# A change to a kernel

A Trainium2 kernel in raw Bass. Each change is traced through the code before it is run; then its result is given, and at the end why.

## The inputs

From the reference program:

~~~python
D_MODEL = 1024
BATCH = 1
SEQ = 512
DEPTH = 1
GRID_W = 64
CTX_LEN = 256
N_MIXERS = 2
N_A_LAYERS = (DEPTH + N_MIXERS - 1) // N_MIXERS
N_B_LAYERS = DEPTH // N_MIXERS
POOL_WINDOWS = (2, 4, 8, 16)
POOL_GROUPS = 4
POOL_GROUP_DIM = D_MODEL // POOL_GROUPS
NA_HEADS = 16
NA_HEAD_DIM = D_MODEL // NA_HEADS
WIN_H = 8
WIN_W = 16
COL_BAND = 2 * WIN_W
D_FF = 2816
CONV_W = 3
ADA_CHUNKS = 6
EPS = 1e-6
NEG_INF = -1e30
DEPTH_2 = 2
CHUNK = 64
Q_BLOCK = 128
N_HEADS = 16
HEAD_DIM = 64
D_ATT = N_HEADS * HEAD_DIM
SSM_GROUP = 16
D_SSM = D_MODEL
N_GROUPS = D_SSM // SSM_GROUP
STATE = 64
_FF_RAW = -(-8 * D_MODEL // 3)
D_FF_2 = -(-_FF_RAW // 256) * 256
N_FOX = (DEPTH_2 + 1) // 2
N_S5 = DEPTH_2 // 2
DT_MIN = 1e-3
DT_MAX = 1e-1
_drawn_inputs = setup_inputs
def setup_inputs(seed=0):
    out = dict(first_inputs(seed))
    for name, value in second_inputs(seed + 1).items():
        if name != "x":
            out[name + "_2"] = value
    return out
def setup_inputs(seed=0):
    import zlib
    import numpy as np
    out = dict(_drawn_inputs(seed))
    spreads = {}
    factors = {'ffn_conv_b': 3.846,
     'fox_q_gain_2': 4.061,
     'fox_k_gain_2': 4.102,
     's5_lam_re_2': 200.0,
     'mix_post_gain_2': 2.757,
     'ffn_post_gain_2': 3.717,
     's5_log_dt_2': 37.28,
     's5_lam_im_2': 34.456,
     's5_b_re_2': 48.048,
     's5_b_im_2': 48.224,
     's5_c_re_2': 48.864,
     's5_c_im_2': 48.12}
    for name, (base, spread) in spreads.items():
        noise = np.random.default_rng([zlib.crc32(name.encode()), seed]).standard_normal(out[name].shape)
        drawn = base * np.exp(spread * noise) if base else spread * noise
        out[name] = jnp.asarray(drawn.astype(out[name].dtype))
    for name, factor in factors.items():
        out[name] = (out[name] * factor).astype(out[name].dtype)
    return out
~~~

## The kernel

This version passes the check below. Parts that the changes do not touch are left out, as marked.

~~~python
from contextlib import ExitStack
import numpy as np
import concourse.bass as bass
from concourse import mybir
P = 128
F32 = mybir.dt.float32
F32R = mybir.dt.float32r
BF16 = mybir.dt.bfloat16
ALU = mybir.AluOpType
ACT = mybir.ActivationFunctionType
D = 1024
T = 512
TB = T // P
KT = D // P
# ... lines 15 to 28 left out
BLK = 8
NBLK = T // BLK
# ... lines 31 to 40 stand in the diff
        "ffn_pre_0", "ffn_pre_1", "ffn_post_0", "ffn_post_1", "s5_d"]
VCOL = {name: KT * i for i, name in enumerate(VECS)}
# ... lines 43 to 64 left out
S_GLU = S_S5I + KT
# ... lines 66 to 70 left out
def landed_table():
    total, table = [0] * RING, []
    for n in range(SLOTS):
        parts = 1
        for first in (S_DN1, S_DN2, S_DN3):
            if first <= n < first + DNS and (n - first) % HALF_DN == SPLIT_PAIR:
                parts = 2
        total[n % RING] += 16 * parts
# ... lines 79 to 85 stand in the diff
TABLE_SLOT = [4 * t for t in range(4)]
class Tally:
    def __init__(self, eng, sem):
        self.eng, self.sem, self.n = eng, sem, 0
    def add(self, ins):
        ins.then_inc(self.sem, 1)
        self.n += 1
    def settle(self):
        self.eng.wait_ge(self.sem, self.n)
def build(nc, dram, out):
    with ExitStack() as ctx:
# ... lines 97 to 104 left out
        def sb(name, shape, dt=F32):
            return at(name, shape, dt, region(int(np.prod(shape)) * (2 if dt == BF16 else 4) // 4))
        def sem(name):
            return ctx.enter_context(nc.semaphore(name))
        xt = sb("xt", [TB, D])
        h_at = region(2 * KT * T)
        hh = at("hh", [KT, T], F32R, h_at)
        hl = at("hl", [KT, T], F32R, h_at + 4 * KT * T)
# ... lines 113 to 153 left out
        NPW = BLK + 1
        pw_re = sb("pw_re", [PAIRS, NPW])
        pw_im = sb("pw_im", [PAIRS, NPW])
        pwn_im = sb("pwn_im", [PAIRS, NPW])
        pwr_re = sb("pwr_re", [PAIRS, BLK])
# ... lines 159 to 165 stand in the diff
        def in_hid(name, shape, dt, col):
            assert col + int(np.prod(shape)) <= HT * 2 * T, name
            return at(name, shape, dt, hid_at + 4 * col)
# ... lines 169 to 187 left out
        s5s = in_hid("s5s", [20, PAIRS], F32, 13 * D)
# ... lines 189 to 218 left out
        QW = NPW * CH
        KPAD = (BLK - 1) * CH
        KW = KPAD + P
# ... lines 222 to 226 left out
        q_tab = in_h("q_tab", [2, 4, QW], F32, 4 * D)
        prod = in_h("prod", [4, QW], F32, 4 * D + 8 * QW)
        prod_b = in_h("prod_b", [PAIRS, CH], F32, 4 * D + 8 * QW)
        btc = in_h("btc", [2, 4, CH], F32, 4 * D + 12 * QW)
# ... lines 231 to 253 stand in the diff
        c_in = sem("c_in")
        rc_zero = sem("rc_zero")
# ... lines 256 to 325 left out
        q_out = sem("q_out")
        w1_out = sem("w1_out")
        k_out = sem("k_out")
# ... lines 329 to 349 left out
        pth_done = sem("pth_done")
        pt_done = sem("pt_done")
# ... lines 352 to 366 stand in the diff
        out_half = sem("out_half")
        ye_done = sem("ye_done")
        yh_done = sem("yh_done")
        y_done = sem("y_done")
        sig_done = sem("sig_done")
# ... lines 372 to 379 left out
        def rows(g):
            return slice(STATE * (g % 2), STATE * (g % 2) + STATE)
        def by_half(g):
            return 4 * (g % 2) + g // 2
# ... lines 384 to 393 left out
        def h_view(h, q, b, half):
            tiles = h[:, 4 * half:4 * half + 4, :]
            if q == 3:
                return tiles.rearrange("p k (s j) -> p k s j", s=BLK)[:, :, :, CH * b:CH * b + CH]
            return tiles[:, :, P * b:P * b + P]
        def t_view(src, q):
# ... lines 400 to 405 stand in the diff
            return y.rearrange("p (s j) -> p s j", s=BLK)
        @block.sync
        def _(sp):
# ... lines 409 to 411 left out
            def load_fm(n, src):
                ring_free(n)
                sp.dma_start(raw[:, n % RING, :], src).then_inc(raw_full[n % RING], 16)
# ... lines 415 to 443 left out
            def load_gains(q):
                if POST[q]:
                    sp.wait_ge(yb_done, 4 * q)
                    sp.dma_start(gpost[:, :], gain_row(POST[q])).then_inc(gain_in, 16)
                if PRE[q]:
                    sp.wait_ge(h_tok, 8 * q)
                    sp.dma_start(gpre[:, :], gain_row(PRE[q])).then_inc(gain_in, 16)
            sp.dma_start(csil[:, :], dram["c"].to_broadcast([P, D])).then_inc(c_in, 16)
# ... lines 452 to 455 left out
            sp.dma_start(rcnt[:, :, PAD:PAD + T], dram["rcnt"].unsqueeze(0).to_broadcast([P, 4, T])).then_inc(rcnt_in, 16)
# ... lines 457 to 465 left out
            for k, name in enumerate(("s5_lam_re", "s5_lam_im")):
                sp.dma_start(s5s[:, k, :], dram[name]).then_inc(s5_small, 16)
            for h in range(2):
                sp.dma_start(s5s[STATE * h:STATE * h + STATE, 2, :],
                             dram["s5_log_dt"][h:h + 1, :].to_broadcast([STATE, PAIRS])).then_inc(s5_small, 16)
            for g in range(8):
                sp.dma_start(d16[0:CH, g, :], dram["vec"][CH * g:CH * g + CH, vcols("s5_d")]).then_inc(s5_small, 16)
# ... lines 473 to 483 left out
            def tables_at(idx, first, t0):
                for t in range(4):
# ... lines 486 to 497 stand in the diff
            def down_loads(first, dn, t0=None):
# ... lines 499 to 508 left out
            for idx in range(1, KT):
                load_pairs(S_V, idx, v_src[2])
                if idx == RING - 1:
                    sp.wait_ge(wf_zero, 1)
                    for c in range(0, P, 2 * HEADS):
                        sp.dma_start(wf_raw[:, :, c:c + HEADS], dram["fox_f"]).then_inc(wf_in, 16)
# ... lines 515 to 525 stand in the diff
                    load_gains(3)
# ... lines 527 to 529 left out
            def w1_load(i):
                if i >= 2:
# ... lines 532 to 548 stand in the diff
            def u_read(i):
                sp.wait_ge(u_out, 16 * (i + 1))
                if i >= 2:
                    sp.wait_ge(st_mm, i - 1)
                sp.dma_start(ub[:, i, :].rearrange("p (g j) -> p g j", g=8),
# ... lines 554 to 560 stand in the diff
                    sp.wait_ge(yh_done, i - 3)
                src = y_dram[i].rearrange("(s c) (g j) -> g c s j", c=CH, g=8)
                for g in range(8):
                    sp.dma_start(yfm[CH * g:CH * g + CH, i, :].rearrange("c (s j) -> c s j", s=BLK), src[g])\
                      .then_inc(y_in[i % 4], 16)
# ... lines 566 to 598 stand in the diff
                load_pairs(S_S5O, idx, dram["s5_w"][2 * KT:3 * KT])
# ... lines 600 to 610 left out
        def _(act):
            own = Tally(act, act_own)
            def hi(n):
                if n >= SLOTS:
                    return
                act.wait_ge(raw_full[n % RING], RAW_LANDED[n])
                if n < S_UP1:
                    act.wait_ge(pool_ws, n + 1)
                act.activation(w_hi[:, n % RING, :], raw[:, n % RING, :], ACT.Copy).then_inc(hi_done, 1)
# ... lines 620 to 622 left out
            def bc_copy(i, dst, b0):
                act.wait_ge(bc_mm, i + 1)
                for h in range(2):
                    act.activation(dst[:, HALF * h:HALF * h + HALF], bank[b0 + h][:, :], ACT.Copy).then_inc(bc_done, 1)
# ... lines 627 to 633 left out
            def evict_h(q, b):
                for h in range(2):
                    act.wait_ge(t_mm, 8 * q + 2 * b + h + 1)
                    src = bank_a(q, 2 * (b % 2) + h)[:, :]
                    act.activation(h_view(hh, q, b, h), t_view(src, q), ACT.Copy).then_inc(hh_done, 1)
            def boundary(q, first):
                for b in range(TB):
# ... lines 641 to 655 left out
                    if b == 3:
                        hi(first + 1)
                    if b:
# ... lines 659 to 665 stand in the diff
                                           accum_out=ss_x[:, b:b + 1]))
# ... lines 667 to 674 left out
            def out_half(q, b):
                act.wait_ge(t_mm, 8 * q + 2 * b + 1)
                src = bank_a(q, 2 * (b % 2))[:, :]
                act.activation(of[:, 0:4, P * b:P * b + P], src.rearrange("p (k t) -> p k t", k=4), ACT.Copy)\
                   .then_inc(of_act, 1)
            def conv_up(first, f, base):
                for j in range(HT):
# ... lines 682 to 694 left out
                    act.activation(scr[:, 1, :], scr[:, 0, :], ACT.Gelu_apprx_tanh).then_inc(act_done, 1)
# ... lines 696 to 704 left out
            def store_tables(i, b0):
                flat = "p a b -> p (a b)"
# ... lines 707 to 713 stand in the diff
                for t in range(2):
                    act.activation(kt[0:CH, 4 * t:4 * t + 4, KPAD:KW],
# ... lines 716 to 733 left out
            def s5_small_functions(part):
                if part == 1:
                    act.wait_ge(s5_small, 16 * 12)
                    act.activation(s5s[:, 3, :], s5s[:, 2, :], ACT.Exp).then_inc(s5_act, 1)
                if part == 2:
                    act.wait_ge(s5_par, 1)
                    act.activation(s5s[:, 6, :], s5s[:, 4, :], ACT.Exp).then_inc(s5_act, 1)
                if part == 3:
                    act.wait_ge(s5_par, 2)
                    act.activation(s5s[:, 9, :], s5s[:, 7, :], ACT.Sin).then_inc(s5_act, 1)
                    act.activation(s5s[:, 10, :], s5s[:, 8, :], ACT.Sin).then_inc(s5_act, 1)
            def startup():
# ... lines 746 to 755 left out
                act.activation(vec_t[0:ADA_B, :], bank[0][0:ADA_B, 0:P], ACT.Copy).then_inc(vec_done, 1)
# ... lines 757 to 797 left out
            def values_out(f, n):
                act.wait_ge(slot_mm, n + 1)
                for b in range(TB):
                    src = (bank_a(1, b) if f == 0 else bank_b(1, b))[:, :].rearrange("p (j c) -> p j c", j=4)
                    act.activation(vo_hi[:, 4 * f + 1:4 * f + 5, P * b:P * b + P], src, ACT.Copy).then_inc(vv_hi, 1)
            def fox():
# ... lines 804 to 819 left out
                for i in range(-1, KT):
# ... lines 821 to 842 left out
                    if nxt is not None:
# ... lines 844 to 853 left out
                        act.activation(gsig[:, nxt % 2, :], bank[0][:, :], ACT.Sigmoid).then_inc(g_done, 1)
# ... lines 855 to 860 left out
                hi(S_UP2)
                boundary(2, S_UP2)
# ... lines 863 to 906 stand in the diff
                    hi(S_GLU + m + 5)
# ... lines 908 to 923 left out
        def _(dve):
            own = Tally(dve, dve_own)
            def lo(n):
                if n >= SLOTS:
                    return
                dve.wait_ge(hi_done, n + 1)
                dve.tensor_tensor(w_lo[:, n % RING, :], raw[:, n % RING, :], w_hi[:, n % RING, :].bitcast(F32),
                                  ALU.subtract).then_inc(lo_done, 1)
            def tt(out_, a, b, op):
                own.add(dve.tensor_tensor(out_, a, b, op))
                own.settle()
            def ts(out_, a, s1, s2, op0, op1=None):
                own.add(dve.tensor_scalar(out_, a, s1, s2, op0) if op1 is None else
                        dve.tensor_scalar(out_, a, s1, s2, op0, op1))
                own.settle()
# ... lines 939 to 947 left out
            def low_h(q, b):
                for h in range(2):
                    dve.wait_ge(hh_done, 8 * q + 2 * b + h + 1)
                    src = bank_a(q, 2 * (b % 2) + h)[:, :]
                    dve.tensor_tensor(h_view(hl, q, b, h), t_view(src, q), h_view(hh, q, b, h).bitcast(F32),
                                      ALU.subtract).then_inc(hl_done, 1)
            def out_half(q, b):
                dve.wait_ge(t_mm, 8 * q + 2 * b + 2)
                src = bank_a(q, 2 * (b % 2) + 1)[:, :]
# ... lines 957 to 1022 left out
            def diagonal(dst, cols):
                shape = [P, KT, P]
# ... lines 1025 to 1081 left out
            def start_tables(t0):
                dve.wait_ge(slot_mm, S_DN1 if t0 == 0 else S_DN2)
                own.add(dve.memset(kt[0:CH, :, 0:KPAD], 0.0))
                if t0 == 0:
# ... lines 1086 to 1092 stand in the diff
                for part, other, op in ((0, 1, ALU.subtract), (1, 0, ALU.add)):
                    own.add(dve.tensor_tensor(bt[:, part, :, :], zr, b_raw[:, part, :, :], ALU.mult))
# ... lines 1095 to 1117 stand in the diff
                    dve.wait_ge(rt_mm, i)
                    dve.wait_ge(q_out, 16 * i)
# ... lines 1120 to 1127 left out
                dve.sem_inc(r_done, 1)
# ... lines 1129 to 1133 left out
                dve.sem_inc(q_done, 1)
            def skip_taps(i):
                shape = [CH, 2, 4, CH]
# ... lines 1137 to 1226 left out
            def fox():
# ... lines 1228 to 1281 left out
                for idx in range(5, KT):
                    lo(S_FO + idx)
# ... lines 1284 to 1314 stand in the diff
                z = sg[:, m % 2, :]
                own.add(dve.tensor_tensor(by_block(z), by_block(z), by_place(yfm[:, m, :]), ALU.mult))
                own.settle()
                own.add(dve.tensor_copy(z_hi[:, m, :], z))
# ... lines 1319 to 1330 stand in the diff
                for idx in range(5, KT):
                    lo(S_S5O + idx)
# ... lines 1333 to 1335 left out
            def startup():
# ... lines 1337 to 1343 left out
                dve.sem_inc(consts, 1)
# ... lines 1345 to 1363 left out
                dve.tensor_tensor(band_lo[:, :, :, :], band_f[:, :, :, :], band_hi[:, :, :, :].bitcast(F32),
                                  ALU.subtract).then_inc(bandl_done, 1)
# ... lines 1366 to 1414 left out
        def _(pool):
            own = Tally(pool, pool_own)
            def tt(out_, a, b, op):
                own.add(pool.tensor_tensor(out_, a, b, op))
                own.settle()
            def ts(out_, a, s1, s2, op0, op1=None):
                own.add(pool.tensor_scalar(out_, a, s1, s2, op0) if op1 is None else
                        pool.tensor_scalar(out_, a, s1, s2, op0, op1))
                own.settle()
# ... lines 1424 to 1428 left out
            pool.sem_inc(ident_done, 1)
# ... lines 1430 to 1436 left out
            pool.sem_inc(ident_done, 1)
            pool.wait_ge(rcnt_in, 16)
            for v, blk in enumerate((0, 1, 3)):
# ... lines 1440 to 1447 left out
                    own.settle()
# ... lines 1449 to 1454 stand in the diff
                pool.wait_ge(s5_act, 1)
                tt(v(4), lam_re, dt, ALU.mult)
                pool.sem_inc(s5_par, 1)
# ... lines 1458 to 1468 left out
                ts(v(8), v(12), -1.0, float(np.pi / 2), ALU.mult, ALU.add)
                pool.sem_inc(s5_par, 1)
# ... lines 1471 to 1476 stand in the diff
                    n = dst.stop - dst.start
                    m_re = pw_re[:, :, mul:mul + 1].to_broadcast([P, PAIRS, n])
                    m_im = pw_im[:, :, mul:mul + 1].to_broadcast([P, PAIRS, n])
                    t1 = s5t[:, 0, 0:PAIRS * n].rearrange("p (a b) -> p a b", b=n)
                    t2 = s5t[:, 1, 0:PAIRS * n].rearrange("p (a b) -> p a b", b=n)
# ... lines 1482 to 1499 left out
                tt(v(13), v(11), lam_im, ALU.mult)
                tt(v(12), v(12), v(13), ALU.subtract)
# ... lines 1502 to 1507 stand in the diff
        @block.tensor
        def _(pe):
# ... lines 1510 to 1513 left out
            def fm_part(n, dst, rh, rl, k0, k1):
                s = n % RING
                for k in range(k0, k1):
                    mm = passes(dst, w_hi[:, s, P * k:P * k + P], w_lo[:, s, P * k:P * k + P], rh[:, k, :], rl[:, k, :],
                                k == 0, k == KT - 1)
                return mm
            def fm_slot(n, dst, rh, rl):
                pe.wait_ge(lo_done, n + 1)
                fm_part(n, dst, rh, rl, 0, KT).then_inc(slot_mm, 1)
            def tm_part(n, k, b, dst, ah, al, first, last):
# ... lines 1524 to 1526 left out
                cols = slice(P * b, P * b + P)
                return passes(dst, ah[:, cols], al[:, cols], wh, wl, first, last)
            def transpose_block(q, b):
                for h in range(2):
# ... lines 1531 to 1543 left out
                    for k in range(4):
                        cols = slice(P * (4 * h + k), P * (4 * h + k) + P)
                        src = xt[:, b, cols] if q == LAST else htok[:, b % 2, cols]
# ... lines 1547 to 1841 left out
            def states(i):
                p = i % 2
# ... lines 1844 to 1850 stand in the diff
                        mm = pe.matmul(bank[6 + p][rows(g), c:c + NBLK], w1[:, p, t, g // 2, rows(g)],
# ... lines 1852 to 1887 stand in the diff
                first_slot(3, S_S5I, bank[4][:, :])
                for i in range(1, KT):
                    if i >= 2:
                        pe.wait_ge(ut_done, i - 1)
# ... lines 1892 to 1911 stand in the diff
                for m in range(RING, KT):
                    glu_part([m], 0, KT)
                for idx in range(4):
                    n = S_S5O + idx
                    pe.wait_ge(lo_done, n + 1)
                    pe.wait_ge(sig_done, 4)
# ... lines 1918 to 1923 left out
                pe.wait_ge(sig_done, KT)
# ... lines 1925 to 2005 left out
~~~

## The check

Each version is built for the chip and then run in the instruction-level simulator with its race detector on. The run must end, and the outputs must be finite and agree with the reference within bounds. A version can fail by a data race, a semaphore race, a deadlock, NaN or inf, wrong values, a read of memory that it has not written, or a refusal by the build. The simulator fills memory that was never written with NaN and refuses most reads of bytes that still belong to an earlier tile.

## Change 1, to the kernel above

~~~diff
--- before.py
+++ after.py
@@ -31,10 +31,8 @@
 CH = 16
 GROUPS = D // CH
 PAIRS = GROUPS // 2
-HPAIRS = PAIRS // 2
 STATE = 64
-LEVELS = 3
-Q2S = 3
+TABS = 4
 HALF = T
 VECS = ["mix_pre_g", "mix_post_g", "ffn_pre_g", "ffn_post_g", "pool_scale",
         "mix_pre_0", "mix_pre_1", "mix_post_0", "mix_post_1",
@@ -79,7 +77,7 @@
         table.append(total[n % RING])
     return table
 RAW_LANDED = landed_table()
-BANK_B = [0, 0, 4, 4, 4, 4]
+BANK_B = [0, 0, 4, 4, 0, 0]
 POST = [None, None, "mix_post_0", "ffn_post_0", "mix_post_1", "ffn_post_1"]
 PRE = [None, "mix_pre_0", "ffn_pre_0", "mix_pre_1", "ffn_pre_1", None]
 LAST = 5
@@ -159,7 +157,10 @@
         pwr_im = sb("pwr_im", [PAIRS, BLK])
         z_re = sb("z_re", [PAIRS])
         z_im = sb("z_im", [PAIRS])
-        factors = sb("factors", [LEVELS + 1, 3, PAIRS])
+        turn8 = sb("turn8", [2, PAIRS])
+        mag8 = sb("mag8", [PAIRS])
+        turn_new = sb("turn_new", [2, 2, NBLK])
+        turn_t = sb("turn_t", [2, 2, NBLK // 2])
         d16 = sb("d16", [8, KT])
         selcol = sb("selcol", [HEADS])
         junk = sb("junk", [2, HALF], BF16)
@@ -231,23 +232,26 @@
         kt = in_h("kt", [8, KW], F32, 4 * D + 12 * QW + 8 * CH)
         dd = in_h("dd", [8, CH], F32, 4 * D + 12 * QW + 8 * CH + 8 * KW)
         us = in_hid("us", [KT, T], F32, 0)
+        ye = in_hid("ye", [KT, T], F32, 0)
         yfm = in_hid("yfm", [KT, T], F32, 0)
         ub = in_hid("ub", [KT, T], F32, 4 * D)
         z_hi = in_hid("z_hi", [KT, T], F32R, 4 * D)
-        xs = in_hid("xs", [2, 2, HPAIRS, NBLK], F32, 8 * D)
+        xs = in_hid("xs", [4, 2, 4, NBLK], F32, 8 * D)
+        turn = in_hid("turn", [2, 2, 4 * NBLK], F32, 10 * D)
+        t_same = in_hid("t_same", [2, 4 * NBLK], F32, 11 * D)
+        t_cross = in_hid("t_cross", [2, 4 * NBLK], F32, 11 * D + T)
         z_lo = in_hid("z_lo", [KT, T], F32R, 8 * D)
         w1 = in_hid("w1", [2, 2, 4, P], F32, 12 * D)
-        ye = in_hid("ye", [4, T], F32, 12 * D)
-        w3 = in_hid("w3", [2, 8, P], F32, 14 * D)
-        q2 = in_hid("q2", [Q2S, 2, 4, QW], F32, 16 * D)
-        terms = in_hid("terms", [2, 2, HPAIRS, NBLK // 2], F32, 16 * D + Q2S * 8 * QW)
+        w3 = in_hid("w3", [TABS, 8, P], F32, 14 * D)
         sg = in_hid("sg", [2, T], F32, 14 * D)
+        q2 = in_hid("q2", [TABS, 2, 4, P], F32, 18 * D)
         gain_dram = nc.dram_tensor("gain_scratch", (ADA_B, P), F32, kind="Internal").ap()
         w1_dram = nc.dram_tensor("w1_scratch", (KT, P, 8 * P), F32, kind="Internal").ap()
-        k_dram = nc.dram_tensor("k_scratch", (KT, CH, 8, KW), F32, kind="Internal").ap()
+        w3_dram = nc.dram_tensor("w3_scratch", (KT, P, 8, P), F32, kind="Internal").ap()
+        turn_dram = nc.dram_tensor("turn_scratch", (KT, P, 2, 4, NBLK), F32, kind="Internal").ap()
         u_dram = nc.dram_tensor("u_scratch", (KT, P, T), F32, kind="Internal").ap()
         y_dram = nc.dram_tensor("y_scratch", (KT, P, T), F32, kind="Internal").ap()
-        q_dram = nc.dram_tensor("q_scratch", (KT, P, 8 * QW), F32, kind="Internal").ap()
+        q_dram = nc.dram_tensor("q_scratch", (KT, P, 8, P), F32, kind="Internal").ap()
         bank = [ctx.enter_context(nc.psum_tensor(f"bank{i}", [P, T], F32)) for i in range(8)]
         small_in = sem("small_in")
         x_in = sem("x_in")
@@ -352,15 +356,18 @@
         pv_mm = sem("pv_mm")
         o_done = sem("o_done")
         w1_in = [sem("w1_in0"), sem("w1_in1")]
-        w3_in = [sem("w3_in0"), sem("w3_in1")]
-        q2_in = [sem(f"q2_in{p}") for p in range(Q2S)]
+        w3_in = [sem(f"w3_in{p}") for p in range(TABS)]
+        q2_in = [sem(f"q2_in{p}") for p in range(TABS)]
+        turn_in = [sem("turn_in0"), sem("turn_in1")]
+        turn_new_done = sem("turn_new_done")
+        turn_out = sem("turn_out")
+        rotated = sem("rotated")
         ub_in = [sem(f"ub_in{i}") for i in range(2)]
         u_out = sem("u_out")
         y_out = sem("y_out")
         y_in = [sem(f"y_in{i}") for i in range(4)]
         ut_done = sem("ut_done")
         st_mm = sem("st_mm")
-        xs_done = sem("xs_done")
         rec_done = sem("rec_done")
         w3_mm = sem("w3_mm")
         out_mm = sem("out_mm")
@@ -400,6 +407,8 @@
             if q == 3:
                 return src.rearrange("p (k j s) -> p k s j", k=4, s=BLK)
             return src.rearrange("p (k t) -> p k t", k=4)
+        def glu_bank(m):
+            return bank[(m + 4) % 8]
         def by_block(y):
             return y.rearrange("p (j s) -> p s j", s=BLK)
         def by_place(y):
@@ -486,12 +495,15 @@
                     i = t0 + t
                     if idx == TABLE_SLOT[t] + 6:
                         sp.wait_ge(q_done, i + 1)
-                        sp.dma_start(q_dram[i], q_tab[:, :, :, :].rearrange("p a b c -> p (a b c)")).then_inc(q_out, 16)
+                        sp.dma_start(q_dram[i], q_tab[:, :, :, CH:QW].rearrange("p a b c -> p (a b) c")).then_inc(q_out, 16)
                     if idx == TABLE_SLOT[t] + 10:
                         sp.wait_ge(w1_done, 2 * i + 2)
                         sp.dma_start(w1_dram[i], w1_new[:, :, :, :].rearrange("p a b c -> p (a b c)")).then_inc(w1_out, 16)
                         sp.wait_ge(kd_done, i + 1)
-                        sp.dma_start(k_dram[i], kt[0:CH, :, :]).then_inc(k_out, 16)
+                        rows_of = w3_dram[i].rearrange("(c s) g m -> s c g m", s=BLK)
+                        for s in range(BLK):
+                            at_s = KPAD - CH * s
+                            sp.dma_start(rows_of[s], kt[0:CH, :, at_s:at_s + P]).then_inc(k_out, 16)
             def load_s5_matrices():
                 sp.dma_start(b_raw[:, :, :, :], dram["s5_b"]).then_inc(s5_big, 16)
                 sp.dma_start(cc[:, :, :, :], dram["s5_c"]).then_inc(s5_big, 16)
@@ -515,11 +527,19 @@
                         sp.dma_start(bf_col[c:c + HEADS, :], dram["fox_bf"]).then_inc(wf_in, 16)
                 if idx == RING + 1:
                     load_gains(2)
+            def turn_store(n):
+                if n % 2 == 0:
+                    k = n // 2
+                    sp.wait_ge(turn_new_done, k + 1)
+                    sp.dma_start(turn_dram[k // 2][:, :, 2 * (k % 2):2 * (k % 2) + 2, :], turn_new[:, :, :, :])\
+                      .then_inc(turn_out, 16)
             for j in range(KT):
                 for t, part in enumerate((0, 1, 3)):
                     load_fm(S_QKG + 3 * j + t, dram["fox_in"][4 * j + part])
+                    turn_store(3 * j + t)
             for idx in range(KT):
                 load_pairs(S_FO, idx, dram["fox_out"])
+                turn_store(3 * KT + idx)
             for n in range(UPS):
                 load_fm(S_UP2 + n, dram["up2"][n])
                 if n == RING + 1:
@@ -532,17 +552,20 @@
                     sp.wait_ge(st_mm, i - 1)
                 sp.dma_start(w1[:, i % 2, :, :, :].rearrange("p a b c -> p (a b c)"), w1_dram[i])\
                   .then_inc(w1_in[i % 2], 16)
+            def turn_load(i):
+                if i >= 2:
+                    sp.wait_ge(rec_done, i - 1)
+                sp.dma_start(turn[:, i % 2, :, :].rearrange("p t c -> p (t c)"),
+                             turn_dram[i].rearrange("p t r j -> p (t r j)")).then_inc(turn_in[i % 2], 16)
             def w3_load(i):
-                if i >= 2:
-                    sp.wait_ge(w3_mm, i - 1)
-                for s in range(BLK):
-                    sp.dma_start(w3[s::BLK, i % 2, :, :], k_dram[i][:, :, KPAD - CH * s:KPAD - CH * s + P])\
-                      .then_inc(w3_in[i % 2], 16)
+                if i >= TABS:
+                    sp.wait_ge(w3_mm, i - TABS + 1)
+                sp.dma_start(w3[:, i % TABS, :, :], w3_dram[i]).then_inc(w3_in[i % TABS], 16)
             def q2_load(i):
-                if i >= Q2S:
-                    sp.wait_ge(out_mm, i - Q2S + 1)
-                sp.dma_start(q2[:, i % Q2S, :, :, :].rearrange("p a b c -> p (a b c)"), q_dram[i])\
-                  .then_inc(q2_in[i % Q2S], 16)
+                if i >= TABS:
+                    sp.wait_ge(out_mm, i - TABS + 1)
+                sp.dma_start(q2[:, i % TABS, :, :, :].rearrange("p a b c -> p (a b) c"), q_dram[i])\
+                  .then_inc(q2_in[i % TABS], 16)
             def u_write(i):
                 sp.wait_ge(ut_done, i + 1)
                 sp.dma_start(u_dram[i], us[:, i, :]).then_inc(u_out, 16)
@@ -554,7 +577,7 @@
                              u_dram[i].rearrange("(g c) (s j) -> (c s) g j", c=CH, s=BLK)).then_inc(ub_in[i % 2], 16)
             def y_write(i):
                 sp.wait_ge(ye_done, i + 1)
-                sp.dma_start(y_dram[i], ye[:, i % 4, :]).then_inc(y_out, 16)
+                sp.dma_start(y_dram[i], ye[:, i, :]).then_inc(y_out, 16)
             def y_read(i):
                 sp.wait_ge(y_out, 16 * (i + 1))
                 if i >= 4:
@@ -566,33 +589,46 @@
             for idx in range(1, RING):
                 load_fm(S_S5I + idx, dram["s5_w"][idx])
             sp.wait_ge(slot_mm, S_S5I)
-            sp.wait_ge(k_out, 16 * KT)
+            sp.wait_ge(k_out, 16 * BLK * KT)
+            sp.wait_ge(turn_out, 16 * PAIRS // 2)
             sp.wait_ge(w1_out, 16 * KT)
             sp.wait_ge(q_out, 16 * KT)
             for i in range(2):
                 w1_load(i)
-                w3_load(i)
+                turn_load(i)
             for i in range(KT):
                 load_fm(S_S5I + RING + i, dram["s5_w"][RING + i])
                 u_write(i)
-                if 2 <= i < 6:
+                if i % 2 == 0:
+                    w3_load(i // 2)
+                else:
+                    q2_load(i // 2)
+                u_read(i)
+                if i >= 2:
                     w1_load(i)
-                    w3_load(i)
-                u_read(i)
-                if i == 2:
-                    load_gains(4)
+                    turn_load(i)
                 if i == 5:
-                    w1_load(6)
-                if i in (3, 4, 6):
-                    q2_load((3, 4, 6).index(i))
-            w1_load(7)
+                    y_write(0)
+                    y_write(1)
+                    y_read(0)
+                    y_read(1)
+            w3_load(4)
+            w3_load(5)
+            q2_load(4)
+            y_write(2)
+            y_write(3)
+            y_read(2)
+            y_read(3)
             w3_load(6)
             w3_load(7)
-            for i in range(KT):
+            for i in range(5, KT):
+                q2_load(i)
+            load_gains(4)
+            for i in (4, 6):
                 y_write(i)
-                if i + Q2S < KT:
-                    q2_load(i + Q2S)
+                y_write(i + 1)
                 y_read(i)
+                y_read(i + 1)
             for m in range(RING, KT):
                 load_fm(S_GLU + m, dram["s5_w"][KT + m])
             for idx in range(KT):
@@ -659,7 +695,7 @@
                         if b == 1 and q in (1, 3):
                             act.wait_ge(w1_out, 16 * 4 * (q // 2 + 1))
                             act.wait_ge(q_out, 16 * 4 * (q // 2 + 1))
-                            act.wait_ge(k_out, 16 * 4 * (q // 2 + 1))
+                            act.wait_ge(k_out, 16 * BLK * 4 * (q // 2 + 1))
                         evict_h(q, b - 1)
                     act.wait_ge(x_done, TB * q + b + 1)
                     own.add(act.activation(junk_h[:, :], xt[:, b, :], ACT.Square, scale=1 / 32,
@@ -707,7 +743,7 @@
                 act.wait_ge(rt_mm, i + 1)
                 if i % 4:
                     act.wait_ge(w1_out, 16 * i)
-                    act.wait_ge(k_out, 16 * i)
+                    act.wait_ge(k_out, 16 * BLK * i)
                 for t in range(2):
                     act.activation(w1_new[:, t, :, :].rearrange(flat), bank[b0 + t][:, :], ACT.Copy).then_inc(w1_done, 1)
                 act.wait_ge(k_mm, i + 1)
@@ -863,44 +899,40 @@
             def evict_u(i):
                 act.wait_ge(slot_mm, S_S5I + i + 1)
                 act.activation(us[:, i, :], bank[4 + i % 2][:, :], ACT.Copy).then_inc(ut_done, 1)
-            def evict_states(i):
-                act.wait_ge(st_mm, i + 1)
-                dst = xs[:, i // 4, :, 4 * (i % 4):4 * (i % 4) + 4, :].rearrange("p t r j -> p t (r j)")
-                act.activation(dst, bank[6 + i % 2][:, :].rearrange("p (t c) -> p t c", t=2), ACT.Copy).then_inc(xs_done, 1)
             def gelu(i):
                 act.wait_ge(out_mm, i + 1)
-                if i >= 4:
-                    act.wait_ge(y_out, 16 * (i - 3))
-                act.activation(ye[:, i % 4, :], bank[i][:, :], ACT.Gelu_apprx_tanh).then_inc(ye_done, 1)
+                act.wait_ge(u_out, 16 * (i + 1))
+                act.activation(ye[:, i, :], bank[i % 4][:, :], ACT.Gelu_apprx_tanh).then_inc(ye_done, 1)
             def high_y(i):
                 act.wait_ge(y_in[i % 4], 16 * BLK * (i // 4 + 1))
                 act.activation(hh[:, i, :], yfm[:, i, :], ACT.Copy).then_inc(yh_done, 1)
-            def half_out(i0):
-                gelu(i0)
-                gelu(i0 + 1)
-                high_y(i0)
-                gelu(i0 + 2)
-                high_y(i0 + 1)
-                gelu(i0 + 3)
-                high_y(i0 + 2)
-                high_y(i0 + 3)
             def gate(m):
                 act.wait_ge(slot_mm, S_GLU + m + 1)
                 if m >= 2:
                     act.wait_ge(z_done, m - 1)
-                act.activation(by_block(sg[:, m % 2, :]), by_place(bank[m][:, :]), ACT.Sigmoid).then_inc(sig_done, 1)
+                act.activation(by_block(sg[:, m % 2, :]), by_place(glu_bank(m)[:, :]), ACT.Sigmoid).then_inc(sig_done, 1)
             def s5():
-                for i in range(KT):
+                for i in range(6):
                     hi(S_S5I + i + LEAD)
                     evict_u(i)
-                    if i >= 2:
-                        evict_states(i - 2)
-                evict_states(KT - 2)
+                gelu(0)
+                gelu(1)
+                hi(S_GLU + 1)
+                evict_u(6)
+                hi(S_GLU + 2)
+                high_y(0)
+                high_y(1)
+                evict_u(7)
                 hi(S_GLU + 3)
-                evict_states(KT - 1)
+                gelu(2)
+                gelu(3)
                 hi(S_GLU + 4)
-                half_out(0)
-                half_out(4)
+                high_y(2)
+                high_y(3)
+                for i in range(4, KT):
+                    gelu(i)
+                for i in range(4, KT):
+                    high_y(i)
                 prime(ACT.Sigmoid)
                 for m in range(KT):
                     gate(m)
@@ -1086,7 +1118,6 @@
                     dve.wait_ge(s5_par, 3)
                     own.add(dve.tensor_copy(pwr_re[:, :, :], pw_re[:, :, 0:BLK][:, :, ::-1]))
                     own.add(dve.tensor_copy(pwr_im[:, :, :], pw_im[:, :, 0:BLK][:, :, ::-1]))
-                    scan_factors()
                 dve.wait_ge(s5_big, 32 if t0 == 0 else 64)
                 zr = z_re[:, :].unsqueeze(2).to_broadcast([P, PAIRS, CH])
                 zi = z_im[:, :].unsqueeze(2).to_broadcast([P, PAIRS, CH])
@@ -1095,23 +1126,6 @@
                     own.add(dve.tensor_tensor(prod_b[:, :, :], zi, b_raw[:, other, :, :], ALU.mult))
                     own.settle()
                     tt(bt[:, part, :, :], bt[:, part, :, :], prod_b[:, :, :], op)
-            def scan_factors():
-                def fac(e, part):
-                    return factors[:, e, part, :]
-                own.add(dve.tensor_copy(fac(0, 0), pw_re[:, :, BLK]))
-                own.add(dve.tensor_copy(fac(0, 1), pwn_im[:, :, BLK]))
-                own.add(dve.tensor_copy(fac(0, 2), pw_im[:, :, BLK]))
-                own.settle()
-                for e in range(1, LEVELS + 1):
-                    before = fac(e - 1, 0), fac(e - 1, 2)
-                    own.add(dve.tensor_tensor(fac(e, 0), before[0], before[0], ALU.mult))
-                    own.add(dve.tensor_tensor(fac(e, 1), before[1], before[1], ALU.mult))
-                    own.add(dve.tensor_tensor(fac(e, 2), before[0], before[1], ALU.mult))
-                    own.settle()
-                    tt(fac(e, 0), fac(e, 0), fac(e, 1), ALU.subtract)
-                    own.add(dve.tensor_scalar(fac(e, 1), fac(e, 2), -2.0, None, ALU.mult))
-                    own.settle()
-                    ts(fac(e, 2), fac(e, 2), 2.0, None, ALU.mult)
             def tables(i):
                 if i % 4:
                     dve.wait_ge(k_mm, i)
@@ -1284,31 +1298,36 @@
                 early_half(2)
                 lo(S_UP2)
                 boundary(2, S_UP2)
-            def mac(half, first, step, n, e):
-                def at_blocks(j):
-                    return xs[:, half, :, :, j:j + (n - 1) * step + 1:step]
-                hs = slice(HPAIRS * half, HPAIRS * half + HPAIRS)
-                now, before = at_blocks(first), at_blocks(first - 2 ** e)
-                real, cross = terms[:, 0, :, :, 0:n], terms[:, 1, :, :, 0:n]
-                f0 = factors[:, e, 0, hs].unsqueeze(1).unsqueeze(3).to_broadcast([P, 2, HPAIRS, n])
-                own.add(dve.tensor_tensor(real, f0, before, ALU.mult))
+            def recurrence(i):
+                p, x = i % 2, xs[:, i % 4, :, :, :].rearrange("p t r j -> p t (r j)")
+                b = bank[6 + p][:, :].rearrange("p (t c) -> p t c", t=2)
+                shape = [P, 2, 4 * NBLK]
+                cos = turn[:, p, 0, :].unsqueeze(1).to_broadcast(shape)
+                sin = turn[:, p, 1, :].unsqueeze(1).to_broadcast(shape)
+                same, cross = t_same[:, :, :], t_cross[:, :, :]
+                dve.wait_ge(st_mm, i + 1)
+                dve.wait_ge(turn_in[p], 16 * (i // 2 + 1))
+                own.add(dve.tensor_tensor(same, b, cos, ALU.mult))
+                own.add(dve.tensor_tensor(cross, b[:, ::-1, :], sin, ALU.mult))
+                own.settle()
+                dve.sem_inc(rotated, 1)
+                own.add(dve.tensor_tensor(same[:, 0, :], same[:, 0, :], cross[:, 0, :], ALU.add))
+                own.add(dve.tensor_tensor(same[:, 1, :], same[:, 1, :], cross[:, 1, :], ALU.subtract))
+                own.settle()
                 for t in range(2):
-                    f = factors[:, e, 1 + t, hs].unsqueeze(2).to_broadcast([P, HPAIRS, n])
-                    own.add(dve.tensor_tensor(cross[:, t, :, :], f, before[:, 1 - t, :, :], ALU.mult))
-                own.settle()
-                tt(real, real, cross, ALU.add)
-                tt(now, now, real, ALU.add)
-            def recurrence(half):
-                dve.wait_ge(xs_done, 4 * half + 4)
-                for e in range(LEVELS):
-                    mac(half, 2 ** (e + 1) - 1, 2 ** (e + 1), NBLK >> (e + 1), e)
-                    if half == 0 and e:
-                        lo(S_GLU + e)
-                top_step = 2 ** LEVELS
-                for j in range(2 * top_step - 1, NBLK, top_step):
-                    mac(half, j, top_step, 1, LEVELS)
-                for e in reversed(range(LEVELS)):
-                    mac(half, 3 * 2 ** e - 1, 2 ** (e + 1), (NBLK >> (e + 1)) - 1, e)
+                    for r in range(4):
+                        cols = slice(NBLK * r, NBLK * r + NBLK)
+                        decay = mag8[:, 4 * i + r:4 * i + r + 1].to_broadcast([P, NBLK])
+                        own.add(dve.tensor_tensor_scan(cross[:, t, cols], decay, same[:, t, cols], 0.0, ALU.mult, ALU.add))
+                own.settle()
+                if i >= 4:
+                    dve.wait_ge(out_mm, i - 3)
+                own.add(dve.tensor_tensor(same, cross, cos, ALU.mult))
+                own.add(dve.tensor_tensor(x, cross[:, ::-1, :], sin, ALU.mult))
+                own.settle()
+                own.add(dve.tensor_tensor(x[:, 0, :], same[:, 0, :], x[:, 0, :], ALU.subtract))
+                own.add(dve.tensor_tensor(x[:, 1, :], same[:, 1, :], x[:, 1, :], ALU.add))
+                own.settle()
                 dve.sem_inc(rec_done, 1)
             def gate(m):
                 dve.wait_ge(sig_done, m + 1)
@@ -1319,12 +1338,14 @@
                 own.settle()
                 dve.tensor_tensor(z_lo[:, m, :], z, z_hi[:, m, :].bitcast(F32), ALU.subtract).then_inc(z_done, 1)
             def s5():
-                for i in range(6):
+                for i in range(KT):
                     lo(S_S5I + i + LEAD)
-                recurrence(0)
+                    if i >= 2:
+                        recurrence(i - 2)
                 lo(S_GLU + 3)
-                recurrence(1)
+                recurrence(KT - 2)
                 lo(S_GLU + 4)
+                recurrence(KT - 1)
                 for m in range(KT):
                     gate(m)
                     lo(S_GLU + m + 5)
@@ -1449,6 +1470,50 @@
                 inner = band_f[:, v, :, PAD:PAD + P]
                 tt(inner, inner, ident[:, :].unsqueeze(1).to_broadcast([P, 4, P]), ALU.subtract)
             pool.sem_inc(band_done, 1)
+            def unit_turn():
+                v = lambda k: s5s[:, k, :]
+                tt(mag8[:, :], v(6), v(6), ALU.mult)
+                tt(v(11), v(10), v(10), ALU.mult)
+                tt(v(12), v(9), v(9), ALU.mult)
+                tt(v(13), v(10), v(9), ALU.mult)
+                for e in range(3):
+                    if e:
+                        tt(mag8[:, :], mag8[:, :], mag8[:, :], ALU.mult)
+                        tt(v(11), turn8[:, 0, :], turn8[:, 0, :], ALU.mult)
+                        tt(v(12), turn8[:, 1, :], turn8[:, 1, :], ALU.mult)
+                        tt(v(13), turn8[:, 0, :], turn8[:, 1, :], ALU.mult)
+                    tt(turn8[:, 0, :], v(11), v(12), ALU.subtract)
+                    ts(turn8[:, 1, :], v(13), 2.0, None, ALU.mult)
+                tt(v(11), turn8[:, 0, :], turn8[:, 0, :], ALU.mult)
+                tt(v(12), turn8[:, 1, :], turn8[:, 1, :], ALU.mult)
+                tt(v(11), v(11), v(12), ALU.add)
+                ts(v(11), v(11), -0.5, 1.5, ALU.mult, ALU.add)
+                for t in range(2):
+                    tt(turn8[:, t, :], turn8[:, t, :], v(11), ALU.mult)
+            def turn_tables(k):
+                pairs = slice(2 * k, 2 * k + 2)
+                re, im = turn_new[:, 0, :, :], turn_new[:, 1, :, :]
+                if k:
+                    pool.wait_ge(turn_out, 16 * k)
+                own.add(pool.memset(re[:, :, 0:1], 1.0))
+                own.add(pool.memset(im[:, :, 0:1], 0.0))
+                own.add(pool.tensor_copy(re[:, :, 1], turn8[:, 0, pairs]))
+                own.add(pool.tensor_copy(im[:, :, 1], turn8[:, 1, pairs]))
+                own.settle()
+                for e in range(6):
+                    n = 2 ** e
+                    last = min(2 * n + 1, NBLK)
+                    src, dst, w = slice(1, last - n), slice(n + 1, last), last - n - 1
+                    m_re = re[:, :, n:n + 1].to_broadcast([P, 2, w])
+                    m_im = im[:, :, n:n + 1].to_broadcast([P, 2, w])
+                    t1, t2 = turn_t[:, 0, :, 0:w], turn_t[:, 1, :, 0:w]
+                    own.add(pool.tensor_tensor(t1, re[:, :, src], m_re, ALU.mult))
+                    tt(t2, im[:, :, src], m_im, ALU.mult)
+                    tt(re[:, :, dst], t1, t2, ALU.subtract)
+                    own.add(pool.tensor_tensor(t1, re[:, :, src], m_im, ALU.mult))
+                    tt(t2, im[:, :, src], m_re, ALU.mult)
+                    tt(im[:, :, dst], t1, t2, ALU.add)
+                pool.sem_inc(turn_new_done, 1)
             def s5_parameters():
                 v = lambda k: s5s[:, k, :]
                 lam_re, lam_im, dt = v(0), v(1), v(3)
@@ -1471,6 +1536,7 @@
                 pool.wait_ge(s5_act, 4)
                 own.add(pool.memset(pw_re[:, :, 0:1], 1.0))
                 own.add(pool.memset(pw_im[:, :, 0:1], 0.0))
+                unit_turn()
                 tt(pw_re[:, :, 1], v(6), v(10), ALU.mult)
                 tt(pw_im[:, :, 1], v(6), v(9), ALU.mult)
                 def power(dst, src, mul):
@@ -1502,6 +1568,8 @@
                 tt(z_im[:, :], v(12), v(14), ALU.mult)
                 pool.sem_inc(s5_par, 1)
             s5_parameters()
+            for k in range(PAIRS // 2):
+                turn_tables(k)
             for i in range(KT):
                 pool.wait_ge(yh_done, i + 1)
                 pool.tensor_tensor(hl[:, i, :], yfm[:, i, :], hh[:, i, :].bitcast(F32), ALU.subtract).then_inc(y_done, 1)
@@ -1844,7 +1912,7 @@
                 pe.wait_ge(ub_in[i % 2], 16 * (i // 2 + 1))
                 pe.wait_ge(w1_in[p], 16 * (i // 2 + 1))
                 if i >= 2:
-                    pe.wait_ge(xs_done, i - 1)
+                    pe.wait_ge(rotated, i - 1)
                 for g in range(8):
                     for t in range(2):
                         c = 4 * NBLK * t + NBLK * (g // 2)
@@ -1852,36 +1920,42 @@
                                        ub[:, i, NBLK * g:NBLK * g + NBLK], start=True, stop=True)
                 mm.then_inc(st_mm, 1)
             def inside(i):
-                p = i % 2
-                pe.wait_ge(w3_in[p], 16 * BLK * (i // 2 + 1))
-                if i in (4, 5):
-                    pe.wait_ge(ut_done, i + 3)
-                if i >= 6:
-                    pe.wait_ge(xs_done, i + 1)
+                p = i % TABS
+                pe.wait_ge(w3_in[p], 16 * (i // TABS + 1))
+                if i >= 4:
+                    pe.wait_ge(ye_done, i - 3)
                 for g in range(8):
-                    mm = pe.matmul(bank[i][:, NBLK * g:NBLK * g + NBLK], w3[:, p, by_half(g), :],
+                    mm = pe.matmul(bank[i % 4][:, NBLK * g:NBLK * g + NBLK], w3[:, p, by_half(g), :],
                                    ub[:, i, NBLK * g:NBLK * g + NBLK], start=g == 0, stop=False, skip_group_check=True)
                 mm.then_inc(w3_mm, 1)
-            def across(i):
-                p = i % Q2S
-                pe.wait_ge(rec_done, i // 4 + 1)
-                pe.wait_ge(q2_in[p], 16 * (i // Q2S + 1))
-                for h in range(2):
-                    for g in range(h, 8, 2):
+            def across_one(i, g, t):
+                return pe.matmul(bank[i % 4][:, NBLK * g + 1:NBLK * g + NBLK], q2[rows(g), i % TABS, t, g // 2, :],
+                                 xs[rows(g), i % 4, t, g // 2, 0:NBLK - 1],
+                                 start=False, stop=g >= 6 and t == 1, skip_group_check=True)
+            def across_two(i):
+                for j in (i, i + 1):
+                    pe.wait_ge(q2_in[j % TABS], 16 * (j // TABS + 1))
+                pe.wait_ge(rec_done, i + 2)
+                for swap in range(2):
+                    for r4 in range(4):
                         for t in range(2):
-                            mm = pe.matmul(bank[i][:, NBLK * g + 1:NBLK * g + NBLK], q2[rows(g), p, t, g // 2, CH:QW],
-                                           xs[rows(g), i // 4, t, 4 * (i % 4) + g // 2, 0:NBLK - 1],
-                                           start=False, stop=g == 7 and t == 1, skip_group_check=True)
+                            across_one(i + swap, 2 * r4, t)
+                            mm = across_one(i + 1 - swap, 2 * r4 + 1, t)
                     mm.then_inc(out_half, 1)
-                    pe.wait_ge(out_half, 2 * i + h + 1)
-                pe.sem_inc(out_mm, 1)
+                    pe.wait_ge(out_half, i + swap + 1)
+                pe.sem_inc(out_mm, 2)
             def glu_part(ms, k0, k1):
                 pe.wait_ge(y_done, k1)
                 for m in ms:
                     if k0 == 0:
                         pe.wait_ge(lo_done, S_GLU + m + 1)
-                        pe.wait_ge(ye_done, m + 1)
-                    mm = fm_part(S_GLU + m, bank[m][:, :], hh, hl, k0, k1)
+                        if m < 2:
+                            pe.wait_ge(ut_done, 7 + m)
+                        elif m < 4:
+                            pe.wait_ge(rotated, 5 + m)
+                        else:
+                            pe.wait_ge(ye_done, m + 1)
+                    mm = fm_part(S_GLU + m, glu_bank(m)[:, :], hh, hl, k0, k1)
                     if k1 == KT:
                         mm.then_inc(slot_mm, 1)
             def s5():
@@ -1892,20 +1966,23 @@
                     fm_slot(S_S5I + i, bank[4 + i % 2][:, :], hh, hl)
                     if i >= 2:
                         states(i - 2)
-                        if i < 6:
-                            inside(i - 2)
-                states(KT - 2)
+                    if i in (4, 6):
+                        inside(i - 4)
+                        inside(i - 3)
+                    if i in (5, 7):
+                        across_two(i - 5)
+                states(6)
+                glu_part([0, 1], 0, 2)
+                states(7)
                 inside(4)
                 inside(5)
-                states(KT - 1)
+                glu_part([2], 0, 2)
+                glu_part([0, 1, 2], 2, 4)
                 inside(6)
                 inside(7)
-                for i in range(4):
-                    across(i)
-                glu_part(range(4), 0, 2)
-                glu_part(range(4), 2, 4)
-                for i in range(4, KT):
-                    across(i)
+                across_two(4)
+                glu_part([3], 0, 4)
+                across_two(6)
                 glu_part(range(4), 4, 6)
                 glu_part([4], 0, 6)
                 glu_part(range(RING), 6, KT)
~~~

### Trace

1. Hunks in order.
- Constants: `TABS = 4`; `BANK_B` entries 4 and 5 become 0; scan constants go.
- Buffers: `turn8`, `mag8`, `turn_new`, `turn_t`, `turn`, `t_same`, `t_cross` are new; `ye` moves to column 0 with 8 slots; `xs`, `w3`, `q2` are re-laid; `w3_dram` and `turn_dram` replace `k_dram`.
- Semaphores: `turn_in`, `turn_new_done`, `turn_out`, `rotated` are added; `xs_done` goes.
- `glu_bank(m)` is bank `(m + 4) % 8`.
- Sync queue: `w3_dram` stores in 8 pieces, `turn_store`, `turn_load`, a new s5 order with `y_write` in pairs.
- Scalar: `gelu`, `gate` and the s5 order, with `high_y` moved up.
- Vector: `recurrence(i)` rotates and scans.
- Pool: `unit_turn`, `turn_tables`.
- Tensor: `states`, `inside`, `across_two`, `glu_part` and their order.

2. Space in the hidden region. `_FF_RAW` is 2731 and the width 2816, so 22 tiles of 128 and 22·1024 = 22528 columns if `HT` is that. `q2` takes 18·1024 + 4·2·4·128 = 22528, which meets `<=`. `xs` is 4·2·4·64 = 2048 (8D to 10D), `turn` 1024 (10D), `t_same` and `t_cross` 512 each (11D to 12D), `w1` 12D to 14D, `w3` 14D to 18D. They abut without overlap. `sg` covers `w3` slot 0, but `gate` waits for finished GLU slots, issued after `inside(7)`.

3. Turn tables. `turn_tables(k)` waits `turn_out >= 16 * k`, and the store of k waits `turn_new_done >= k + 1`, so one store is in flight. Stores happen at even n from 0 to 30, which is 16 stores; `16 * PAIRS // 2` = 256 = 16·16. Doubling at e = 0 gives n = 1, last = 3, src 1:2, dst 2:3; at e = 5, n = 32, last = 64, w = 31, inside `turn_t`'s 32. All columns 0 to 63 are written. `v(9)` and `v(10)` are the sines after `s5_act >= 4`; `v(6)` is the exponential.

4. `w3_dram` stores. Eight DMAs per i add 128 to `k_out`; each scalar wait names whole groups, `16 * BLK * i`, and the next table in `kt` is gated behind that wait. The final `16 * BLK * KT` counts all of them.

5. Aliasing of `ye` and `us`. `gelu(i)` overwrites `us[:, i]`, and waits `u_out >= 16 * (i + 1)`. Could a later `u_write` fill that count? `u_read(i)` waits the same value on the sync queue before the next `u_write`, so only one is ever in flight. That line closes it.

6. States and recurrence. `states(i)` writes bank 6 + i % 2 after `rotated >= i - 1`, and `dve.sem_inc(rotated, 1)` follows a settle on both reads of the bank. `recurrence(i)` waits `st_mm` and `turn_in`; slot i % 4 of `xs` is reused after `out_mm >= i - 3`. At i = 4 that needs `out_mm` 1, met by `across_two(0)`, which itself needs of the recurrences only `rec_done` 2. Each Vector operation has at most one PSUM tensor.

7. Progress of the sync queue at i = 5. `y_write(0)` needs `ye_done` 1, hence `gelu(0)`, `out_mm` 1, `across_two(0)` at tensor trip 5, `rec_done` 2, and q2 slots 0 and 1 loaded at trips 1 and 3. `turn_load(5)` needs `rec_done` 4, from Vector trip 5. No cycle appears.

8. Paired y transfers. The queue now issues `y_write(0)`, `y_write(1)`, then `y_read(0)`. Both writes do `.then_inc(y_out, 16)`. `y_read(0)` waits `y_out >= 16`. Are the two increments ordered? `y_write(1)` waits only `ye_done >= 2`, an order on the Scalar engine, not on the first transfer. The old loop had `y_write(i)` followed by `y_read(i)`, so one write was in flight per wait. The Trainium skill's DMA page states that completion is not FIFO per issuing engine, and that two DMAs in flight on one semaphore let a wait pass before the earlier one has landed. So 16 can be met by the second write's increment, or a mix, while `y_dram[0]` is still unwritten. `y_read(1)` at 32 is sound. The same shape recurs at `y_write(2)`, `y_write(3)`, then `>= 48`, and for pairs 4 and 6. The pattern is unconditional, independent of schedule. Elsewhere the kernel rotates semaphores per slot (`y_in[i % 4]`, `w1_in`, `w3_in`), but `y_out` is a single one.

9. Moved `high_y(0)`. Scalar order is now `evict_u(6)`, `hi(S_GLU + 2)`, `high_y(0)`, `high_y(1)`, `evict_u(7)`. `high_y(0)` writes `hh[:, 0, :]`. Who still reads it? `fm_slot(S_S5I + 7, ..., hh, hl)` at tensor trip 7 reads every `hh[:, k]`. `evict_u(6)` shows slot S_S5I + 6 finished, not 7. `y_in[0]` descends from `across_two(0)` at trip 5. `glu_part(range(RING), 6, KT)` after [0..3] and [4] points to RING 5, so the raw data for S_GLU + 2 needs only slot S_S5I + 5 freed. No printed wait puts slot 7 before that write. The old order had `evict_states(KT - 1)`, with `st_mm` 8, in front of every `high_y`; that wait went with the removed block. This is a second fault, a write against a read of `hh`, and the Pool's `hl[:, 0, :]` write follows it.

10. Banks afterwards. GLU 0 and 1 use banks 4 and 5 after `ut_done` 7 and 8; 2 and 3 use 6 and 7 after `rotated` 7 and 8; 4 to 7 use banks 0 to 3 after `ye_done` 5 to 8. `inside(4)` waits `ye_done` 1. `across_two` interleaves row halves between two banks, and waits `out_half` before swapping. Those hold.

11. Weighing. Two faults stand: the shared `y_out` wait of step 8, and the unprotected `hh` overwrite of step 9. The wait in `y_read(0)` comes first, since `high_y(0)` needs the data that this read delivers. It is present on every schedule. A semaphore race is the forecast; the data race on `hh` is the next most likely report.

Verdict before the run: it fails with a semaphore race (chance of passing: 5 in 100).

### Result

The version failed with a semaphore race.

~~~text
SemaphoreRace: SP (I-835) waits for semaphore $227 y_out >= 16, which can be met by SP (I-831) (incremented it to 16) and also by SP (I-833) (incremented it to 32): on hardware the wait may pass after either.
~~~

## Trying a fix

Step 8 found it: SP I-831 and I-833 are likely `y_write(0)` and `y_write(1)`, and I-835 waits `y_out >= 16`. Each read must count its whole pair; that mends all four pairs. Step 9's `hh` overwrite also needs slot S_S5I + 7 finished, so `evict_u(7)` moves ahead.

~~~diff
--- before.py
+++ after.py
@@ -580,5 +580,5 @@
                 sp.dma_start(y_dram[i], ye[:, i, :]).then_inc(y_out, 16)
             def y_read(i):
-                sp.wait_ge(y_out, 16 * (i + 1))
+                sp.wait_ge(y_out, 32 * (i // 2 + 1))
                 if i >= 4:
                     sp.wait_ge(yh_done, i - 3)
@@ -921,7 +921,7 @@
                 evict_u(6)
                 hi(S_GLU + 2)
+                evict_u(7)
                 high_y(0)
                 high_y(1)
-                evict_u(7)
                 hi(S_GLU + 3)
                 gelu(2)
~~~

Both reads of a pair wait for 32, 64, 96 or 128, and the next pair is written only after those waits, so every counted increment is needed. `evict_u(7)` waits for the last reader of `hh`; tensor trip 7 needs nothing from `high_y(0)`, so no cycle appears. No semaphore or space is added. A hidden fault in the banks of the boundary after the GLU, which rests on left-out lines, is the main risk. Chance of passing: 82 in 100.

The patched version passed the check.

The run confirms that `y_out` and the moved `evict_u(7)` pass together; it does not test the move alone, and the patched version was not run on a chip. The patch cures the fault: no read passes before both stores of its pair. The odd reads already waited for 32, 64, 96 and 128, so only the waits of the even reads change. Given up is the overlap of each even read with the odd store. A semaphore per parity in `y_write` and `y_read` would also do.

## Why change 1 failed

The message shows the deciding fault: the wait for 16 counts the first store's increment, and the second store's increment is ordered neither after that wait nor after the first increment. The Trainium skill's DMA page, as step 8 uses it, gives the same hazard. Before the change `y_read(i)` followed each `y_write(i)`, so one store was in flight at each wait.

A chip would be harmed by that page's account: `y_read(0)` could fetch stale `y_dram[0]`, and `yfm` shares column 0 with `ye`, whose store may still be reading (not run).

The trace in hindsight. Step 8 decided it, with the right statements and counts.

Step 9's second fault, `high_y(0)` writing `hh` while slot S_S5I + 7 may still read it, was not reported. Its failure was not run. The patched version does not have it: `evict_u(7)`, which waits for `slot_mm` to reach S_S5I + 8, now stands before `high_y(0)`. That step rests partly on `ring_free`, which is left out, and on an inferred `RING` of 5.

The patched version leaves the space, turn-table, recurrence and bank lines of steps 2 to 7 and 10 unchanged and passes the check.

To carry over. When a change pairs DMA stores that used to alternate with a wait, recount each wait on their shared semaphore with every store that can then be in flight. When a block is removed or an order moved, list which of its waits also protected a buffer that is overwritten next.
